# First DeepNorm layer norm: statistics taken in quarters over rotating PSUM banks, and the output projection started per merged tile

A Trainium2 kernel in raw Bass, reviewed for correctness before it was run.

## The reference

~~~python
import math
import jax, jax.numpy as jnp
from jax import lax
import numpy as np
D_MODEL = 1024
BATCH = 1
SEQ = 512
DEPTH = 1
N_META = 16
BLOCK = 128
PAD = BLOCK - N_META
HEAD_DIM = 64
N_HEADS_A = 8
N_KV_A = 2
GROUP_A = N_HEADS_A // N_KV_A
WINDOW = 128
N_HEADS_B = 8
T5_BUCKETS = 32
T5_MAX_DIST = 128
PEER_HEADS = 8
PEER_NKEYS = 128
PEER_EXPERTS = PEER_NKEYS * PEER_NKEYS
PEER_DQ = 256
PEER_TOPK = 16
PEER_CHUNK = 128
LN_EPS = 1e-5
NEG = -1e30
DEEPNORM_ALPHA = (2 * DEPTH) ** 0.25
DEEPNORM_BETA = (8 * DEPTH) ** -0.25
FORGET_BIAS = 3.0
W_QA = N_HEADS_A * HEAD_DIM
W_KA = N_KV_A * HEAD_DIM
W_B = N_HEADS_B * HEAD_DIM
IN_SIZES = (W_QA, W_KA, W_KA, W_B, W_B, W_B, N_HEADS_B, D_MODEL, D_MODEL)
IN_VALUE_COLS = (False, False, True, False, False, True, False, False, False)
IN_COLS = W_QA + 2 * W_KA + 3 * W_B + N_HEADS_B + 2 * D_MODEL
kernel_name = 'hybrid_swa_fox_peer_block'
def layer_norm(x, g, b):
    xf = x.astype(jnp.float32)
    mu = jnp.mean(xf, axis=-1, keepdims=True)
    xc = xf - mu
    var = jnp.mean(xc * xc, axis=-1, keepdims=True)
    y = xc * lax.rsqrt(var + LN_EPS) * g.astype(jnp.float32) + b.astype(jnp.float32)
    return y.astype(x.dtype)
def t5_bucket(n):
    max_exact = T5_BUCKETS // 2
    nf = jnp.maximum(n, 1).astype(jnp.float32)
    large = max_exact + (jnp.log(nf / max_exact) / math.log(T5_MAX_DIST / max_exact)
                         * (T5_BUCKETS - max_exact)).astype(jnp.int32)
    large = jnp.minimum(large, T5_BUCKETS - 1)
    return jnp.where(n < max_exact, n, large)
def sliding_window_attention(q, k, v, sinks, rel_table):
    B, P = q.shape[0], q.shape[1]
    nb = P // BLOCK
    qb = q.reshape(B, nb, BLOCK, N_KV_A, GROUP_A, HEAD_DIM)
    kb = k.reshape(B, nb, BLOCK, N_KV_A, HEAD_DIM)
    vb = v.reshape(B, nb, BLOCK, N_KV_A, HEAD_DIM)
    def with_prev(t):
        prev = jnp.pad(t, ((0, 0), (1, 0), (0, 0), (0, 0), (0, 0)))[:, :-1]
        return jnp.concatenate([prev, t], axis=2)
    kk, vv = with_prev(kb), with_prev(vb)
    s = jnp.einsum('bnqhgd,bnkhd->bnhgqk', qb, kk).astype(jnp.float32) * (HEAD_DIM ** -0.5)
    qi = jnp.arange(BLOCK)[:, None] + BLOCK
    kj = jnp.arange(2 * BLOCK)[None, :]
    dist = qi - kj
    bias = rel_table[t5_bucket(jnp.maximum(dist, 0))]
    bias = bias.reshape(BLOCK, 2 * BLOCK, N_KV_A, GROUP_A).transpose(2, 3, 0, 1).astype(jnp.float32)
    kabs = jnp.arange(nb)[:, None] * BLOCK - BLOCK + kj
    valid = (dist >= 0) & (dist < WINDOW) & (kabs[:, None, :] >= PAD)
    s = jnp.where(valid[None, :, None, None], s + bias, NEG)
    sink = jnp.broadcast_to(
        sinks.reshape(N_KV_A, GROUP_A)[None, None, :, :, None, None].astype(jnp.float32),
        s.shape[:-1] + (1,))
    p = jax.nn.softmax(jnp.concatenate([s, sink], axis=-1), axis=-1)[..., :-1]
    o = jnp.einsum('bnhgqk,bnkhd->bnqhgd', p.astype(v.dtype), vv)
    return o.reshape(B, P, N_HEADS_A * HEAD_DIM)
def forgetting_attention(q, k, v, log_f):
    B, P = q.shape[0], q.shape[1]
    nb = P // BLOCK
    c = jnp.cumsum(log_f, axis=1).transpose(0, 2, 1)
    outs = []
    for n in range(nb):
        q0, q1 = n * BLOCK, (n + 1) * BLOCK
        s = jnp.einsum('bqhd,bkhd->bhqk', q[:, q0:q1], k[:, :q1]).astype(jnp.float32) * (HEAD_DIM ** -0.5)
        s = s + (c[:, :, q0:q1, None] - c[:, :, None, :q1])
        qidx = jnp.arange(q0, q1)[:, None]
        kidx = jnp.arange(q1)[None, :]
        valid = (kidx <= qidx) & (kidx >= PAD)
        p = jax.nn.softmax(jnp.where(valid, s, NEG), axis=-1)
        outs.append(jnp.einsum('bhqk,bkhd->bqhd', p.astype(v.dtype), v[:, :q1]))
    return jnp.concatenate(outs, axis=1).reshape(B, P, N_HEADS_B * HEAD_DIM)
def mixer_sublayer(h, w_in, b_in, sinks, rel_table, w_pa, w_pb, w_o):
    B, L, _ = h.shape
    z = h @ w_in + b_in
    offs = np.cumsum(IN_SIZES)[:-1].tolist()
    qa, ka, va, qb, kb, vb, fb, ga, gb = jnp.split(z, offs, axis=-1)
    def heads(t, n_heads):
        t = jnp.pad(t, ((0, 0), (PAD, 0), (0, 0)))
        return t.reshape(B, PAD + L, n_heads, HEAD_DIM)
    log_f = jnp.pad(jax.nn.log_sigmoid(fb.astype(jnp.float32)), ((0, 0), (PAD, 0), (0, 0)))
    oa = sliding_window_attention(heads(qa, N_HEADS_A), heads(ka, N_KV_A), heads(va, N_KV_A),
                                  sinks, rel_table)[:, PAD:]
    ob = forgetting_attention(heads(qb, N_HEADS_B), heads(kb, N_HEADS_B), heads(vb, N_HEADS_B),
                              log_f)[:, PAD:]
    merged = jax.nn.sigmoid(ga) * (oa @ w_pa) + jax.nn.sigmoid(gb) * (ob @ w_pb)
    return merged @ w_o
def peer_ffn(h, w_q, sub_keys, u, v):
    B, L, D = h.shape
    T = B * L
    n_chunks = -(-T // PEER_CHUNK)
    xt = jnp.pad(h.reshape(T, D), ((0, n_chunks * PEER_CHUNK - T), (0, 0))).reshape(n_chunks, PEER_CHUNK, D)
    K = PEER_TOPK
    def chunk(xc):
        q = (xc @ w_q).reshape(PEER_CHUNK, PEER_HEADS, 2, PEER_DQ // 2)
        sc = jnp.einsum('chpd,hpkd->chpk', q, sub_keys).astype(jnp.float32)
        top_s, top_i = lax.top_k(sc, K)
        cand = top_s[:, :, 0, :, None] + top_s[:, :, 1, None, :]
        best_s, best_flat = lax.top_k(cand.reshape(PEER_CHUNK, PEER_HEADS, K * K), K)
        ia = jnp.take_along_axis(top_i[:, :, 0], best_flat // K, axis=-1)
        ib = jnp.take_along_axis(top_i[:, :, 1], best_flat % K, axis=-1)
        expert = ia * PEER_NKEYS + ib
        g = jax.nn.softmax(best_s, axis=-1).astype(xc.dtype)
        u_sel = u[expert]
        v_sel = v[expert]
        a = jax.nn.gelu(jnp.einsum('cd,chkd->chk', xc, u_sel), approximate=False) * g
        return jnp.einsum('chk,chkd->cd', a, v_sel)
    out = lax.map(chunk, xt)
    return out.reshape(n_chunks * PEER_CHUNK, D)[:T].reshape(B, L, D)
def setup_inputs(seed: int = 0) -> dict:
    key = jax.random.key(seed)
    ks = jax.random.split(key, 24)
    f32 = jnp.float32
    D = D_MODEL
    beta = DEEPNORM_BETA
    nrm = lambda k, shape, s: jax.random.normal(k, shape, f32) * s
    x = nrm(ks[0], (BATCH, SEQ, D), 1.0)
    meta_tokens = nrm(ks[1], (N_META, D), 1.0)
    emb_ln_g = 1.0 + nrm(ks[2], (D,), 0.02)
    emb_ln_b = nrm(ks[3], (D,), 0.02)
    rel_bias = nrm(ks[4], (T5_BUCKETS, N_HEADS_A), 0.5)
    in_keys = jax.random.split(ks[5], len(IN_SIZES))
    w_in = jnp.concatenate(
        [nrm(kk, (DEPTH, D, n), D ** -0.5 * (beta if isv else 1.0))
         for kk, n, isv in zip(in_keys, IN_SIZES, IN_VALUE_COLS)], axis=-1)
    b_in = nrm(ks[6], (DEPTH, IN_COLS), 0.02)
    f0 = W_QA + 2 * W_KA + 3 * W_B
    b_in = b_in.at[:, f0:f0 + N_HEADS_B].add(FORGET_BIAS)
    attn_sinks = nrm(ks[7], (DEPTH, N_HEADS_A), 0.5)
    w_pa = nrm(ks[8], (DEPTH, W_QA, D), W_QA ** -0.5 * beta)
    w_pb = nrm(ks[9], (DEPTH, W_B, D), W_B ** -0.5 * beta)
    w_o = nrm(ks[10], (DEPTH, D, D), D ** -0.5 * beta)
    ln1_g = 1.0 + nrm(ks[11], (DEPTH, D), 0.02)
    ln1_b = nrm(ks[12], (DEPTH, D), 0.02)
    peer_wq = nrm(ks[13], (DEPTH, D, PEER_HEADS * PEER_DQ), D ** -0.5)
    peer_subkeys = nrm(ks[14], (DEPTH, PEER_HEADS, 2, PEER_NKEYS, PEER_DQ // 2), (PEER_DQ // 2) ** -0.5)
    peer_u = nrm(ks[15], (DEPTH, PEER_EXPERTS, D), D ** -0.5 * beta)
    peer_v = nrm(ks[16], (DEPTH, PEER_EXPERTS, D), beta)
    ln2_g = 1.0 + nrm(ks[17], (DEPTH, D), 0.02)
    ln2_b = nrm(ks[18], (DEPTH, D), 0.02)
    return {'x': x, 'meta_tokens': meta_tokens, 'emb_ln_g': emb_ln_g, 'emb_ln_b': emb_ln_b,
            'rel_bias': rel_bias, 'w_in': w_in, 'b_in': b_in, 'attn_sinks': attn_sinks,
            'w_pa': w_pa, 'w_pb': w_pb, 'w_o': w_o, 'ln1_g': ln1_g, 'ln1_b': ln1_b,
            'peer_wq': peer_wq, 'peer_subkeys': peer_subkeys, 'peer_u': peer_u, 'peer_v': peer_v,
            'ln2_g': ln2_g, 'ln2_b': ln2_b}
def reference(x, meta_tokens, emb_ln_g, emb_ln_b, rel_bias, w_in, b_in, attn_sinks, w_pa, w_pb, w_o,
              ln1_g, ln1_b, peer_wq, peer_subkeys, peer_u, peer_v, ln2_g, ln2_b):
    B = x.shape[0]
    meta = jnp.broadcast_to(meta_tokens[None].astype(x.dtype), (B, N_META, D_MODEL))
    h = layer_norm(jnp.concatenate([meta, x], axis=1), emb_ln_g, emb_ln_b)
    for l in range(DEPTH):
        y = mixer_sublayer(h, w_in[l], b_in[l], attn_sinks[l], rel_bias, w_pa[l], w_pb[l], w_o[l])
        h = layer_norm(DEEPNORM_ALPHA * h + y, ln1_g[l], ln1_b[l])
        y = peer_ffn(h, peer_wq[l], peer_subkeys[l], peer_u[l], peer_v[l])
        h = layer_norm(DEEPNORM_ALPHA * h + y, ln2_g[l], ln2_b[l])
    return h[:, N_META:]
_drawn_inputs = setup_inputs
def setup_inputs(seed=0):
    import zlib
    import numpy as np
    out = dict(_drawn_inputs(seed))
    spreads = {}
    factors = {'meta_tokens': 21.143,
     'rel_bias': 3.852,
     'attn_sinks': 64.0,
     'ln2_g': 8.243,
     'ln2_b': 8.334}
    for name, (base, spread) in spreads.items():
        noise = np.random.default_rng([zlib.crc32(name.encode()), seed]).standard_normal(out[name].shape)
        drawn = base * np.exp(spread * noise) if base else spread * noise
        out[name] = __import__('jax').numpy.asarray(drawn.astype(out[name].dtype))
    for name, factor in factors.items():
        out[name] = (out[name] * factor).astype(out[name].dtype)
    return out
~~~

## The kernel before

This version passed the check below.

Parts that the change does not touch are left out, as marked.

~~~python
from contextlib import ExitStack
import numpy as np
import concourse.bass as bass
from concourse import mybir
P = 128
D = 1024
SEQ = 512
META = 16
COLS = SEQ + META
HALF = COLS // 2
KT = D // P
NBLK = SEQ // P
HEADS = 8
HD = 64
NKEYS = 128
TOPK = 16
BUCKETS = 32
EPS = 1e-5
ALPHA = 2.0 ** 0.25
NEG = -1e30
LOWEST = -3.0e38
GATE_SCALE = 2.0 ** 15
RING = 4
N_PROJ = 19
N_MERGE = 24
N_OUT = 8
N_PQ = 16
FIRST_MERGE = N_PROJ
N_GATE = 2 * (KT - 1)
FIRST_MIX = FIRST_MERGE + N_GATE
FIRST_OUT = FIRST_MERGE + N_MERGE
FIRST_PQ = FIRST_OUT + N_OUT
FIRST_U = FIRST_PQ + N_PQ
FIRST_V = FIRST_U + NKEYS
UNITS = 2 * NBLK * HEADS
EXTRA = 16
PARTS = P // EXTRA
DENSE = SEQ - P - EXTRA
LAST = FIRST_V + NKEYS
PADDED = 64
CHUNK = 8
BATCHES = DENSE // CHUNK
STORED = 16
STORES = DENSE // STORED
VGROUP = 8
GATHERS = 7
SLOTS = HEADS * TOPK
MORE = SLOTS // PARTS
COLUMNS = SLOTS + MORE
NEAR, FAR_COLS = 4, 4
CANDS = NEAR * TOPK + (TOPK - NEAR) * FAR_COLS
DECODE = [4, 16, 48, 84]
TURN = [None, 21, 57, 93]
BATCH_AT = [23 + 2 * b for b in range(16)] + [59 + 2 * b for b in range(16)] + [95 + b for b in range(14)]
LOW_BY_ACT = 32
SEARCHES = sorted([(FIRST_PQ + 4 + 2 * h, FIRST_PQ + 5 + 2 * h, 0, h) for h in range(HEADS)] +
# ... lines 57 to 59 left out
UNIT_FIRST = [first for first, _, _, _ in SEARCHES]
UNIT_SECOND = [second for _, second, _, _ in SEARCHES]
DOT, AXPY = 0, 1
HALF_SLOTS = SLOTS // 2
ITEMS = ([(DOT, j) for j in range(HALF_SLOTS)] +
# ... lines 65 to 69 left out
DOTS_DONE = [max(i + 1 for i, it in enumerate(ITEMS) if it == (DOT, j)) for j in range(COLUMNS)]
COEF = 16
# ... lines 72 to 102 left out
AHEAD = 3
ITEMS_AT = [0]
# ... lines 105 to 110 left out
ALU = mybir.AluOpType
ACT = mybir.ActivationFunctionType
AX = mybir.AxisListType
C_ID, C_MASK, C_IOTA, C_IOTA16, C_EPS, C_ONE, C_SUM = 0, 128, 256, 384, 400, 401, 402
C_COLS = 402 + EXTRA
class Chain:
    def __init__(self, eng, sem):
        self.eng, self.sem, self.n, self.past = eng, sem, 0, 0
    def mark(self, ins):
        ins.then_inc(self.sem, 1)
        self.n += 1
    def settle(self):
        self.eng.wait_ge(self.sem, self.n + self.past)
    def settle_apart(self, memset, spare):
        self.settle()
        memset(spare, 0.0)
    def link(self, ins):
        self.mark(ins)
        self.settle()
# ... lines 130 to 148 left out
PAIRED = UNITS // 2
STEPS = [(u, u + 1) for u in range(0, PAIRED, 2)] + [(u,) for u in range(PAIRED, UNITS)]
N_STEPS = len(STEPS)
# ... lines 152 to 157 left out
TILES = [4] * 16 + [2] * 16 + [3, 3, 2, 2, 2, 2, 2, 0] + [0] * 8
def tiles_before(s):
    return sum(TILES[:s])
def slab_ended(s):
    done, before = tiles_before(s + 1) // KT, tiles_before(s) // KT
    return done - 1 if 0 <= s < N_STEPS and done > before else None
def block_ended(s):
    return STEPS[s][-1] // HEADS if 0 <= s < N_STEPS and STEPS[s][-1] % HEADS == HEADS - 1 else None
def build(nc, x, meta, consts, buckets, outside, norm_cols, b_cols, rel_bias, sinks, w_proj, w_merge, w_out,
          w_pq, subkeys, u_exp, v_exp, u_rows, norm_rows, out):
    ctx = ExitStack()
    with ctx:
        def sem(name):
            return ctx.enter_context(nc.semaphore(name))
        def place(stack, **specs):
            return [stack.enter_context(nc.sbuf_tensor(n, s, t)) for n, (s, t) in specs.items()]
# ... lines 174 to 177 left out
        hT_hi, hT_lo = place(ctx, hT_hi=([P, KT, COLS], F32R), hT_lo=([P, KT, COLS], F32R))
        ident = cst[:, C_ID:C_ID + P]
        mask = cst[:, C_MASK:C_MASK + P]
        ones, = place(ctx, ones=([P, P], F32))
# ... lines 182 to 187 left out
        with ExitStack() as s:
            late_gates, = place(s, late_gates=([P, N_GATE // 2, SEQ], F32))
        acc, = place(ctx, acc=([P, KT, SEQ], F32))
        with ExitStack() as s:
            xin, xT = place(s, xin=([P, 5, D], F32), xT=([P, 2, COLS], F32))
            stats, mv, rs = place(s, stats=([P, 5, 12], F32), mv=([P, 5, 2], F32), rs=([P, 4, 5], F32))
        with ExitStack() as s:
            vT, logf = place(s, vT=([P, 5, COLS], F32), logf=([HEADS, 6, COLS], F32))
        with ExitStack() as s:
            oT_hi, oT_lo = place(s, oT_hi=([P, 2, 4, SEQ], F32R), oT_lo=([P, 2, 4, SEQ], F32R))
            with ExitStack() as t:
                kaT, qbT, kbT = place(t, kaT=([P, COLS], F32), qbT=([P, 4, SEQ], F32), kbT=([P, 4, COLS], F32))
                vN, vM = place(t, vN=([P, NBLK, 640], F32), vM=([META, 640], F32))
                ckB, cq = place(t, ckB=([P, HEADS, COLS], F32), cq=([P, NBLK, HEADS], F32))
                pexp, pT, pM = place(t, pexp=([P, 2, COLS], F32), pT=([P, 2, SEQ], F32), pM=([META, 2, 2, P], F32))
                nmax, rsum, sexp, snk = place(t, nmax=([P, UNITS], F32), rsum=([P, 2, UNITS], F32),
                                              sexp=([P, UNITS], F32), snk=([P, 2, HEADS], F32))
                with ExitStack() as v:
                    relb, buck, wrow = place(v, relb=([BUCKETS, HEADS], F32), buck=([BUCKETS, 3 * P], F32),
                                             wrow=([HEADS, 2, 3 * P], F32))
                early_gates, = place(t, early_gates=([P, N_GATE // 2, SEQ], F32))
            gate, mix = place(s, gate=([P, 2, 2, SEQ], F32), mix=([P, 2, 2, SEQ], F32))
            m_hi, m_lo = place(s, m_hi=([P, KT, SEQ], F32R), m_lo=([P, KT, SEQ], F32R))
        with ExitStack() as s:
            diag, unit_h = place(s, diag=([P, 2 * NBLK, P], F32), unit_h=([P, 2, SEQ], F32))
            stats1, mv1, rs1 = place(s, stats1=([P, NBLK, 12], F32), mv1=([P, NBLK, 2], F32), rs1=([P, 5, NBLK], F32))
        with ExitStack() as s:
            h_row, y_row = place(s, h_row=([P, D], F32), y_row=([P, D], F32))
            y_more, = place(s, y_more=([P, D], F32))
            dots, coef, idx, g_row = place(s, dots=([P, COLUMNS], F32), coef=([P, COLUMNS], F32),
                                           idx=([P, COLUMNS], U32), g_row=([P, COLUMNS], F32))
            idx_last, = place(s, idx_last=([P, SLOTS], U32))
            keys, best, gsum = place(s, keys=([P, 2, SLOTS], F32), best=([P, 2, SLOTS], F32), gsum=([P, 3, HEADS], F32))
            iabT, gT_hi, gT_lo, iota_h = place(s, iabT=([P, P // CHUNK, 2, CHUNK], F16), gT_hi=([P, P], F16),
                                                   gT_lo=([P, P], F32), iota_h=([P, NKEYS, 2], F16))
            stats2, mv2, rs2 = place(s, stats2=([P, NBLK, 12], F32), mv2=([P, NBLK, 2], F32), rs2=([P, 5, NBLK], F32))
            with ExitStack() as t:
                now, rest, cand, topv = place(t, now=([P, 2, 2, NKEYS], F32), rest=([P, 2 * NKEYS], F32),
                                              cand=([P, CANDS], F32), topv=([P, 2, TOPK], F32))
                topi, flat, pos = place(t, topi=([P, 2, 2, SLOTS], U32), flat=([P, 2, SLOTS], U32), pos=([P, 4, SLOTS], U32))
                posh, far, toph, iota_t = place(t, posh=([P, 4, SLOTS], F16), far=([P, SLOTS], F16), toph=([P, 2, SLOTS, 2], F16),
                                           iota_t=([P, TOPK, TOPK], F16))
            with ExitStack() as t:
                gel_in, = place(t, gel_in=([P, RING, DENSE], F32))
            place(s, top_space=([P, 2904], F32))
            gelu, = place(s, gelu=([P, RING, DENSE], F32))
            with ExitStack() as t:
                sk_raw, sk_hi, sk_lo = place(t, sk_raw=([P, 2 * HEADS, NKEYS], F32),
                                             sk_hi=([P, 2 * HEADS, NKEYS], F32R), sk_lo=([P, 2 * HEADS, NKEYS], F32R))
                pq_hi, pq_lo, sc = place(t, pq_hi=([P, 2, SEQ], F32R), pq_lo=([P, 2, SEQ], F32R), sc=([P, 2, SEQ], F32))
            gat, = place(s, gat=([P, GATHERS, D], F32))
            with ExitStack() as t:
                hotAB, hotG_hi, hotG_lo = place(
                    t, hotAB=([P, 2, CHUNK, NKEYS, 2], F16),
                    hotG_hi=([P, 2, CHUNK // 2, NKEYS, 2], F16), hotG_lo=([P, 2, CHUNK // 2, NKEYS, 2], F16))
                gates, = place(t, gates=([P, 2, NKEYS, STORED], F32))
            with ExitStack() as t:
                act_t, act_hi, act_lo = place(t, act_t=([P, RING, DENSE], F32), act_hi=([P, RING, DENSE], F32R),
                                              act_lo=([P, RING, DENSE], F32R))
                gate_even, _, gate_odd = place(t, gate_even=([P, STORES, VGROUP * STORED], F32),
                                               gate_pad=([P, PADDED], F32),
                                               gate_odd=([P, STORES, VGROUP * STORED], F32))
                gate_in = (gate_even, gate_odd)
        h_more = acc[:, :, 0:P]
        eq = y_more[:, :].bitcast(F16).rearrange("p (h j i) -> p h j i", h=HEADS, i=TOPK)
        psS = ctx.enter_context(nc.psum_tensor("psS", [P, 2, 2 * SEQ], F32))
        psT = ctx.enter_context(nc.psum_tensor("psT", [P, 2 * SEQ], F32))
        psO = ctx.enter_context(nc.psum_tensor("psO", [P, 2, SEQ], F32))
        banks = [psS[:, 0, 0:SEQ], psS[:, 0, SEQ:], psS[:, 1, 0:SEQ], psS[:, 1, SEQ:],
                 psT[:, 0:SEQ], psT[:, SEQ:], psO[:, 0, :], psO[:, 1, :]]
        def out_bank(m):
            return (m + 4) % KT
        wide = [psS[:, 0, :], psS[:, 1, :], psT[:, :], psO[:, :, :].rearrange("p o q -> p (o q)")]
        w_dram = nc.dram_tensor("w_dram", [P, HEADS, 3 * P], F32).ap()
        c_dram = nc.dram_tensor("c_dram", [HEADS, COLS], F32).ap()
        sc_dram = nc.dram_tensor("sc_dram", [NBLK, P, 2 * HEADS * NKEYS], F32).ap()
        gelu_dram = nc.dram_tensor("gelu_dram", [NKEYS, P, DENSE], F32).ap()
        gates_dram = nc.dram_tensor("gates_dram", [NKEYS // VGROUP, P, STORES, VGROUP * STORED], F32).ap()
        idx_dram = nc.dram_tensor("idx_dram", [EXTRA, SLOTS], U32).ap()
        g_dram = nc.dram_tensor("g_dram", [EXTRA, SLOTS], F32).ap()
        v_rows = v_exp.rearrange("b a d -> (b a) d")
        cst_in, bias_in, x_in, keys_in = sem("cst_in"), sem("bias_in"), [sem(f"x_in{t}") for t in range(5)], sem("keys_in")
        landed = [sem(f"landed{r}") for r in range(RING)]
        hi_done, lo_done, slab_used = sem("hi_done"), sem("lo_done"), sem("slab_used")
        std_done, norm_done, turned, xT_done, hT_hi_done, hT_lo_done = (
            sem("std_done"), sem("norm_done"), sem("turned"), sem("xT_done"), sem("hT_hi_done"), sem("hT_lo_done"))
        evacuated = sem("evacuated")
        z_done, soft_done, c_done, c_out, ck_in, c_turned = (
            sem("z_done"), sem("soft_done"), sem("c_done"), sem("c_out"), sem("ck_in"), sem("c_turned"))
        w_mm, w_done, w_stored, biasA_in = sem("w_mm"), sem("w_done"), sem("w_stored"), sem("biasA_in")
        v_turned, v_ready = sem("v_turned"), sem("v_ready")
        s_mm, nmax_done, exp_done, p_done, p_turned, pT_done, pM_done = (
            sem("s_mm"), sem("nmax_done"), sem("exp_done"), sem("p_done"), sem("p_turned"), sem("pT_done"), sem("pM_done"))
        pv_mm, o_hi_done, o_lo_done = sem("pv_mm"), sem("o_hi_done"), sem("o_lo_done")
        gate_in_done = sem("gate_in_done")
        gate_done, mix_done, m_hi_done, m_lo_done = sem("gate_done"), sem("mix_done"), sem("m_hi_done"), sem("m_lo_done")
        r_done, h_done = sem("r_done"), sem("h_done")
        r_turned, r_stats_done, var1_done, std1_done = sem("r_turned"), sem("r_stats_done"), sem("var1_done"), sem("std1_done")
        rs1_done, diag_done, shift_done, spread_done, unit_done = (
            sem("rs1_done"), sem("diag_done"), sem("shift_done"), sem("spread_done"), sem("unit_done"))
# ... lines 288 to 328 left out
        def split_hi(act, n):
            act.wait_ge(landed[n % RING], 16 * (n // RING + 1))
            if n >= RING:
                act.wait_ge(slab_used, n - RING + 1)
            nc.scalar.activation(hi[:, n % RING, :], raw[:, n % RING, :], ACT.Copy).then_inc(hi_done, 1)
        def split_lo(dve, n):
# ... lines 335 to 353 left out
        def _(sp):
# ... lines 355 to 366 left out
            for n in range(RING, LAST):
# ... lines 368 to 392 left out
                if v == 20:
                    sp.wait_ge(slab_used, FIRST_V)
                    sp.dma_start(gain_shift[:, :, :].rearrange("p r d -> p (r d)"),
                                 norm_rows.rearrange("r d -> (r d)").partition_broadcast(P)).then_inc(rows_in, 16)
# ... lines 397 to 431 left out
        def _(act):
# ... lines 433 to 452 left out
            for b in range(NBLK + 1):
                act.wait_ge(v_turned, b + 1)
                if b < NBLK:
                    nc.scalar.activation(vN[:, b, :], psS[:, b % 2, 0:640], ACT.Copy).then_inc(v_ready, 1)
                else:
                    nc.scalar.activation(vM[:, :], psT[0:META, 0:640], ACT.Copy).then_inc(v_ready, 1)
            for s in range(N_STEPS + 4):
# ... lines 460 to 472 left out
                if v is not None:
                    act.wait_ge(slab_used, FIRST_MERGE + v + 1)
                    tile = N_PROJ + 8 * (v % 2) + v // 2
                    nc.scalar.activation(gate_input(v), psS[:, v % 2, SEQ:], ACT.Identity,
# ... lines 477 to 496 left out
            for m in range(KT):
# ... lines 498 to 503 left out
                else:
                    for j in range(3):
                        n = FIRST_MIX + m + j
                        split_hi(act, n + AHEAD)
                        if j < 2:
                            act.wait_ge(slab_used, n + 1)
                            nc.scalar.activation(gate[:, m % 2, j, :], psS[:, m % 2, j * SEQ:(j + 1) * SEQ], ACT.Sigmoid,
                                                 bias=bcol[:, N_PROJ + 8 * j + m:N_PROJ + 8 * j + m + 1]).then_inc(gate_done, 1)
                act.wait_ge(mix_done, m + 1)
                nc.scalar.activation(m_hi[:, m, :], mix[:, m % 2, 0, :], ACT.Copy).then_inc(m_hi_done, 1)
            for m in range(N_OUT):
                split_hi(act, FIRST_OUT + m + AHEAD)
            act.wait_ge(var1_done, 1)
            nc.scalar.activation(rs1[:, 0, :], mv1[:, :, 1], ACT.Sqrt, bias=eps).then_inc(std1_done, 1)
            act.wait_ge(rs1_done, 1)
            for t in range(NBLK):
                nc.scalar.activation(diag[:, NBLK + t, :], ident, ACT.Copy, scale=rs1[:, 4, t:t + 1]).then_inc(shift_done, 1)
            for k in range(KT):
                act.wait_ge(unit_done, k + 1)
# ... lines 523 to 529 left out
            for q in range(N_PQ + 1):
                if q < N_PQ:
                    n = FIRST_PQ + q
                    split_hi(act, n + AHEAD)
                    act.wait_ge(slab_used, n + 1)
                    if q >= 2:
                        act.wait_ge(sc_mm, q - 1)
                    nc.scalar.activation(pq_hi[:, q % 2, :], pq_bank(q), ACT.Copy).then_inc(pq_hi_done, 1)
                if q >= 1:
                    act.wait_ge(sc_mm, q)
                    if q >= 3:
                        act.wait_ge(sc_out[(q - 1) % 2], 16 * ((q - 1) // 2))
                    nc.scalar.activation(sc[:, (q - 1) % 2, :], banks[4 + (q - 1) % 4], ACT.Copy).then_inc(sc_done, 1)
            def gate_exp(t):
                act.wait_ge(less_done, t + 1)
# ... lines 545 to 596 left out
            for s in range(2 * NKEYS):
                v = s - NKEYS
                if v + AHEAD >= 0 and v + AHEAD < NKEYS:
                    w = v + AHEAD
                    act.wait_ge(act_done, w + 1)
                    if w >= RING:
                        act.wait_ge(slab_used, FIRST_V + w - RING + 1)
                    nc.scalar.activation(act_hi[:, w % RING, :], act_t[:, w % RING, :], ACT.Copy).then_inc(ahi_done, 1)
                if s < NKEYS:
                    act.wait_ge(slab_used, FIRST_U + s + 1)
                    if s >= RING:
                        act.wait_ge(gelu_out[s % RING], 16 * (s // RING))
                    nc.scalar.activation(gelu[:, s % RING, :], banks[s % RING][:, 0:DENSE], ACT.Gelu).then_inc(gelu_done, 1)
                if s + RING < 2 * NKEYS:
                    split_hi(act, FIRST_U + s + RING)
# ... lines 612 to 618 left out
                if s in TURN:
                    act.wait_ge(idx_turned, TURN.index(s))
                    nc.scalar.activation(gT_hi[:, :], banks[5][:, 0:P], ACT.Copy, scale=GATE_SCALE).then_inc(gT_hi_done, 1)
                if (stored_chunks + 1) * (STORED // CHUNK) <= evacuated_batches:
                    store_chunk(stored_chunks)
# ... lines 624 to 641 left out
        def _(dve):
            own = Chain(dve, dve_step)
            V = nc.vector
# ... lines 645 to 680 left out
            for n in range(N_PROJ):
                split_lo(dve, n + AHEAD)
                dve.wait_ge(slab_used, n + 1)
                bias = bcol[:, n:n + 1]
                def halves(v):
# ... lines 686 to 692 left out
                if 1 <= n <= 4 or 7 <= n <= 10:
                    dst = (qaT[:, n - 1, :] if n <= 4 else qbT[:, n - 7, :])
                    V.tensor_scalar(dst, psS[:, n % 2, 0:SEQ], bias, HD ** -0.5, ALU.add, ALU.mult).then_inc(evacuated, 1)
                else:
                    dst = kaT[:, :] if n == 5 else vT[:, 0, :] if n == 6 else (
# ... lines 698 to 718 left out
            for s in range(N_STEPS + 4):
# ... lines 720 to 731 left out
                if s < N_STEPS:
                    u, count = STEPS[s][0], len(STEPS[s])
                    window, n, h, tile, half = unit_of(u)
                    L = width_of(u)
                    S = psS[:, s % 2, 0:count * L].rearrange("p (g k) -> p g k", g=count)
# ... lines 737 to 762 left out
                if last_step:
                    for v, first in placed(s - 1):
                        probs = pexp[:, (s - 1) % 2, first:first + width_of(v)]
                        ins = V.tensor_scalar(probs, probs, rsum[:, 1, v:v + 1], None, ALU.mult)
                    ins.then_inc(p_done, 1)
                v = slab_ended(s - 1)
                if v is not None:
                    split_lo(dve, FIRST_MERGE + v + AHEAD)
                w = block_ended(s - 3)
                if w is not None:
                    dve.wait_ge(o_hi_done, w + 1)
                    cols = slice((w % NBLK) * P, (w % NBLK + 1) * P)
                    V.tensor_tensor(oT_lo[:, w // NBLK, :, cols], psO[:, w % 2, :].rearrange("p (t q) -> p t q", t=4),
                                    oT_hi[:, w // NBLK, :, cols].bitcast(F32), ALU.subtract).then_inc(o_lo_done, 1)
            for m in range(KT):
                last = FIRST_MIX + m if m < KT - 1 else FIRST_OUT - 1
                for n in range(FIRST_MIX + m, last + 1):
                    split_lo(dve, n + AHEAD)
                dve.wait_ge(slab_used, last + 1)
                dve.wait_ge(gate_done, 2 * m + 2)
                if m >= 2:
                    dve.wait_ge(m_hi_done, m - 1)
                for j in range(2):
                    own.mark(V.tensor_tensor(mix[:, m % 2, j, :], banks[4 + 2 * (m % 2) + j], gate[:, m % 2, j, :], ALU.mult))
                own.settle()
                V.tensor_tensor(mix[:, m % 2, 0, :], mix[:, m % 2, 0, :], mix[:, m % 2, 1, :], ALU.add).then_inc(mix_done, 1)
                dve.wait_ge(m_hi_done, m + 1)
                V.tensor_tensor(m_lo[:, m, :], mix[:, m % 2, 0, :], m_hi[:, m, :].bitcast(F32),
                                ALU.subtract).then_inc(m_lo_done, 1)
            def half_stats(c):
                dve.wait_ge(r_turned, c + 1)
                for t in range(NBLK):
                    ins = V.bn_stats(stats1[:, t, 6 * c:6 * c + 6], banks[4 + t])
                    if t < NBLK - 1:
                        own.mark(ins)
                ins.then_inc(r_stats_done, 1)
                dve.wait_ge(r_stats_done, c + 1)
            for m in range(KT):
                split_lo(dve, FIRST_OUT + m + AHEAD)
                own.link(V.tensor_tensor(acc[:, m, :], hT_hi[:, m, 0:SEQ].bitcast(F32), hT_lo[:, m, 0:SEQ].bitcast(F32),
                                         ALU.add))
                dve.wait_ge(slab_used, FIRST_OUT + m + 1)
                V.scalar_tensor_tensor(acc[:, m, :], acc[:, m, :], ALPHA, psS[:, m % 2, 0:SEQ],
                                       ALU.mult, ALU.add).then_inc(r_done, 1)
                if m == KT // 2 + 1:
                    half_stats(0)
            half_stats(1)
            for t in range(NBLK):
                own.mark(V.bn_aggr(mv1[:, t, :], stats1[:, t, :]))
            own.settle()
            V.tensor_copy(rs1[:, 1, :], mv1[:, :, 1]).then_inc(var1_done, 1)
            dve.wait_ge(var1_done, 1)
            dve.wait_ge(std1_done, 1)
            own.link(V.reciprocal(rs1[:, 3, :], rs1[:, 0, :]))
            newton(rs1[:, 3, :], rs1[:, 1, :], rs1[:, 2, :])
            V.scalar_tensor_tensor(rs1[:, 4, :], mv1[:, :, 0], -1.0, rs1[:, 3, :], ALU.mult, ALU.mult).then_inc(rs1_done, 1)
            for t in range(NBLK):
                V.tensor_scalar(diag[:, t, :], ident, rs1[:, 3, t:t + 1], None, ALU.mult).then_inc(diag_done, 1)
            dve.wait_ge(spread_done, 2)
            for k in range(KT + 1):
                if k < KT:
                    own.link(V.tensor_tensor(acc[:, k, :], acc[:, k, :], banks[1], ALU.mult))
                    if k >= 2:
                        dve.wait_ge(h_done, k - 1)
                    V.tensor_tensor(unit_h[:, k % 2, :], acc[:, k, :], banks[3], ALU.add).then_inc(unit_done, 1)
                if k >= 1:
                    dve.wait_ge(h_done, k)
                    V.tensor_tensor(hT_lo[:, k - 1, 0:SEQ], acc[:, k - 1, :], hT_hi[:, k - 1, 0:SEQ].bitcast(F32),
                                    ALU.subtract).then_inc(hT_lo_done, 1)
            dve.wait_ge(sk_hi_done, 1)
            V.tensor_tensor(sk_lo[:, :, :], sk_raw[:, :, :], sk_hi[:, :, :].bitcast(F32), ALU.subtract).then_inc(sk_done, 1)
            def top_first(k):
# ... lines 835 to 843 left out
                for p in range(2):
                    own.mark(V.max_index(topi[:, t % 2, p, first], topv[:, p, 0:8], now[:, r, p, :]))
                    ins = V.match_replace(rest[:, p * NKEYS:(p + 1) * NKEYS], topv[:, p, 0:8], now[:, r, p, :], LOWEST)
                    if p == 0:
                        own.mark(ins)
                    else:
                        ins.then_inc(now_used, 1)
                dve.wait_ge(now_used, k + 1)
                own.settle_apart(V.memset, spare[:, :])
# ... lines 853 to 900 left out
            def decode(t, p):
# ... lines 902 to 918 left out
                else:
                    ins.then_inc(decoded, 1)
            def gate_weights(t):
                dve.wait_ge(g_exp_done, t + 1)
# ... lines 923 to 928 left out
                if 0 < t < NBLK - 1:
                    ins.then_inc(g_done, 1)
                    return
                number = keys[:, 0, :] if t == 0 else rest[:, 0:SLOTS]
# ... lines 933 to 1012 left out
            for s in range(2 * NKEYS):
# ... lines 1014 to 1016 left out
                if 0 <= v + AHEAD < NKEYS:
# ... lines 1018 to 1029 left out
                    V.tensor_tensor(act_t[:, w % RING, :].rearrange("p (q t) -> p q t", t=STORED),
                                    gel_in[:, w % RING, :].rearrange("p (q t) -> p q t", t=STORED),
                                    gate_in[g % 2][:, :, at:at + STORED], ALU.mult).then_inc(act_done, 1)
                if 0 <= v + 2 < NKEYS:
                    w = v + 2
                    dve.wait_ge(ahi_done, w + 1)
                    if w >= RING:
                        dve.wait_ge(slab_used, FIRST_V + w - RING + 1)
                    V.tensor_tensor(act_lo[:, w % RING, :], act_t[:, w % RING, :], act_hi[:, w % RING, :].bitcast(F32),
                                    ALU.subtract).then_inc(alo_done, 1)
# ... lines 1040 to 1096 left out
        def _(pe):
            mm, turn = nc.tensor.matmul, nc.tensor.transpose
            def slab(n, slot, out_ap, x_h, x_l, ks, ends=(True, True)):
                for a, (k, kx) in enumerate(ks):
                    wh, wl = slab_parts(slot, k)
# ... lines 1102 to 1111 left out
            for k in range(KT):
# ... lines 1113 to 1116 left out
                turn(psS[:, k % 2, SEQ:COLS], xin[0:META, NBLK, k * P:(k + 1) * P],
                     ident[0:META, 0:META]).then_inc(turned, 1)
            pe.wait_ge(bias_in, 64)
            mm(psO[0:HEADS, 0, 0:3 * P], relb[:, :], buck[:, :], start=True, stop=True).then_inc(w_mm, 1)
            pe.wait_ge(xT_done, KT)
            for n in range(N_PROJ):
# ... lines 1123 to 1127 left out
                else:
                    for b in range(2):
# ... lines 1130 to 1136 left out
                        last = slab(n, n % RING, psS[:, n % 2, b * SEQ:b * SEQ + HALF], lambda k: hT_hi[:, k, half],
                                    lambda k: hT_lo[:, k, half], all_k)
                last.then_inc(slab_used, 1)
                if n == 6:
                    pe.wait_ge(c_done, 1)
# ... lines 1142 to 1168 left out
            for s in range(-1, N_STEPS + 2):
# ... lines 1170 to 1183 left out
                for done in range(tiles_before(max(s, 0)), tiles_before(s + 1)):
# ... lines 1185 to 1191 left out
                    if k == KT - 1:
                        last.then_inc(slab_used, 1)
                if 1 <= s <= N_STEPS:
                    pe.wait_ge(p_done, s)
                    if s >= 2:
                        pe.wait_ge(pT_done, s - 1)
                        pe.wait_ge(pM_done, max(1, meta_count(s - 2)))
                    at = at_meta = 0
                    for _, c, width, b in pieces_at(s - 1):
                        src = pexp[:, (s - 1) % 2, c:c + width]
                        if b is None:
                            last = turn(psT[0:META, SEQ + at_meta:SEQ + at_meta + P], src, ident)
                            at_meta += P
                        else:
                            last = turn(psT[:, at:at + P], src, ident)
                            at += P
                    last.then_inc(p_turned, 1)
                if s >= 2:
                    pe.wait_ge(pT_done, s - 1)
                    pe.wait_ge(pM_done, max(1, meta_count(s - 2)))
                    at = at_meta = 0
                    for u in STEPS[s - 2]:
                        window, n, h, tile, half = unit_of(u)
                        w = u // HEADS
                        if w >= 2 and h == 0:
                            pe.wait_ge(o_hi_done, w - 1)
                            pe.wait_ge(o_lo_done, w - 1)
# ... lines 1219 to 1221 left out
                        for a, (_, _, b) in enumerate(pieces):
                            ends = dict(start=a == 0, stop=a == len(pieces) - 1)
                            if b is None:
                                last = mm(dst, vM[:, f:f + HD], pM[:, s % 2, at_meta, :], **ends)
                                at_meta += 1
                            else:
                                last = mm(dst, vN[:, b, f:f + HD], pT[:, s % 2, at:at + P], **ends)
                                at += P
                    last.then_inc(pv_mm, 1)
            pe.wait_ge(o_lo_done, 2 * NBLK)
            for m in range(KT):
                for j in (range(3) if m == KT - 1 else (2,)):
                    n = FIRST_MIX + m + (j if m == KT - 1 else 0)
                    pe.wait_ge(lo_done, n + 1)
                    if j < 2:
                        last = slab(n, n % RING, psS[:, m % 2, j * SEQ:(j + 1) * SEQ], tokens, tokens_lo, all_k)
                    else:
                        if m >= 2:
                            pe.wait_ge(mix_done, m - 1)
                        for e in range(2):
                            last = slab(n, n % RING, banks[4 + 2 * (m % 2) + e], lambda k: oT_hi[:, e, k, :],
                                        lambda k: oT_lo[:, e, k, :], [(4 * e + k, k) for k in range(4)])
                    last.then_inc(slab_used, 1)
            pe.wait_ge(ones_set, 1)
            def turn_sum(k):
                pe.wait_ge(r_done, k + 1)
                if k == KT // 2:
                    pe.wait_ge(r_stats_done, 1)
                for t in range(NBLK):
                    at = k % (KT // 2) * P
                    last = turn(banks[4 + t][:, at:at + P], acc[:, k, t * P:(t + 1) * P], ident)
                if k % (KT // 2) == KT // 2 - 1:
                    last.then_inc(r_turned, 1)
            pe.wait_ge(gate_done, 2 * KT)
            for m in range(N_OUT):
                n = FIRST_OUT + m
                pe.wait_ge(lo_done, n + 1)
                pe.wait_ge(m_lo_done, KT)
                if m >= 2:
                    pe.wait_ge(r_done, m - 1)
                slab(n, n % RING, psS[:, m % 2, 0:SEQ], lambda k: m_hi[:, k, :], lambda k: m_lo[:, k, :],
                     all_k).then_inc(slab_used, 1)
                if m >= 1:
                    turn_sum(m - 1)
            turn_sum(KT - 1)
            for part, (done, bank) in enumerate(((diag_done, 1), (shift_done, 3))):
                pe.wait_ge(done, NBLK)
                for t in range(NBLK):
                    last = mm(banks[bank][:, t * P:(t + 1) * P], ones[:, :], diag[:, part * NBLK + t, :],
                              start=True, stop=True)
                last.then_inc(spread_done, 1)
            for q in range(3):
                pe.wait_ge(lo_done, FIRST_PQ + q + 1)
            for k in range(KT):
                pe.wait_ge(hT_lo_done, KT + k + 1)
                for q in range(3):
                    n = FIRST_PQ + q
                    last = slab(n, n % RING, pq_bank(q), tokens, tokens_lo, [(k, k)], ends=(k == 0, k == KT - 1))
                    if k == KT - 1:
                        last.then_inc(slab_used, 1)
            for q in range(3, N_PQ + 1):
                if q < N_PQ:
                    n = FIRST_PQ + q
                    pe.wait_ge(lo_done, n + 1)
                    if q >= 4:
                        pe.wait_ge(pq_lo_done, q - 1 if q >= 6 else q - 3)
                    slab(n, n % RING, pq_bank(q), tokens, tokens_lo, all_k).then_inc(slab_used, 1)
                for c in ((0, 1) if q == 3 else (2, 3) if q == 4 else (q - 1,)):
                    pe.wait_ge(sk_done, 1)
# ... lines 1291 to 1293 left out
                    for t in range(NBLK):
                        toks = slice(t * P, (t + 1) * P)
                        last = split_product(banks[4 + c % 4][:, toks], pq_hi[:, c % 2, toks], pq_lo[:, c % 2, toks],
                                             sk_hi[:, c, :], sk_lo[:, c, :], True, True)
                    last.then_inc(sc_mm, 1)
# ... lines 1299 to 1302 left out
            def gate_matrices(b):
# ... lines 1304 to 1308 left out
                for c in range(CHUNK):
                    dst = banks[4 + 2 * r + c // 4][:, (c % 4) * P:(c % 4 + 1) * P]
                    q, s = c // 2, c % 2
                    mm(dst, hotAB[:, r, q, :, s], hotG_hi[:, r, q, :, s], start=True, stop=False)
                    last = mm(dst, hotAB[:, r, q, :, s], hotG_lo[:, r, q, :, s], start=False, stop=True)
                last.then_inc(G_mm, 1)
            def turn_keys(t):
# ... lines 1316 to 1320 left out
                turn(banks[4][:, P:2 * P], keys[:, 1, :], ident)
                turn(banks[5][:, 0:P], best[:, t % 2, :], ident).then_inc(idx_turned, 1)
            pe.wait_ge(sc_done, N_PQ)
            batch = 0
            for s in range(NKEYS):
                n = FIRST_U + s
                pe.wait_ge(lo_done, n + 1)
                if s >= RING:
                    pe.wait_ge(gelu_done, s - RING + 1)
                slab(n, n % RING, banks[s % RING][:, 0:DENSE], dense, dense_lo, all_k).then_inc(slab_used, 1)
                if s == 0:
                    for k in range(KT):
# ... lines 1333 to 1343 left out
            for v in range(NKEYS):
# ... lines 1345 to 1363 left out
                if v < NKEYS - 1:
                    last.then_inc(slab_used, 1)
            for k in range(KT):
                pe.wait_ge(y_added, max(k + 1, 6))
# ... lines 1368 to 1392 left out
def kernel(x, meta_tokens, emb_ln_g, emb_ln_b, rel_bias, w_in, b_in, attn_sinks, w_pa, w_pb, w_o,
# ... lines 1394 to 1431 left out
    for name, v in ins.items():
        v = np.ascontiguousarray(v)
        arrays[f"in_{name}"] = v
        args.append(nc.dram_tensor(f"in_{name}", v.shape, mybir.dt.from_np(v.dtype), kind="ExternalInput").ap())
    out = nc.dram_tensor("out_0", (SEQ, D), F32, kind="ExternalOutput").ap()
# ... lines 1437 to 1440 left out
~~~

## The change

The layer norm after the mixer needs token-row mean and variance, which come from transposing each residual tile into PSUM and running `bn_stats`. The change takes these statistics per pair of tiles instead of per four, so most of the work hides under the output projection and only one small quarter is left after it. A `sum_bank` map rotates the quarters over banks 4/5, 6/7, 1/3 and 4/5 so that transposes rarely wait for the reads. The first output slab also starts as soon as each merged tile is split, instead of waiting for all eight.

~~~diff
--- before.py
+++ after.py
@@ -209,9 +209,9 @@
             gate, mix = place(s, gate=([P, 2, 2, SEQ], F32), mix=([P, 2, 2, SEQ], F32))
             m_hi, m_lo = place(s, m_hi=([P, KT, SEQ], F32R), m_lo=([P, KT, SEQ], F32R))
         with ExitStack() as s:
             diag, unit_h = place(s, diag=([P, 2 * NBLK, P], F32), unit_h=([P, 2, SEQ], F32))
-            stats1, mv1, rs1 = place(s, stats1=([P, NBLK, 12], F32), mv1=([P, NBLK, 2], F32), rs1=([P, 5, NBLK], F32))
+            stats1, mv1, rs1 = place(s, stats1=([P, NBLK, 24], F32), mv1=([P, NBLK, 2], F32), rs1=([P, 5, NBLK], F32))
         with ExitStack() as s:
             h_row, y_row = place(s, h_row=([P, D], F32), y_row=([P, D], F32))
             y_more, = place(s, y_more=([P, D], F32))
             dots, coef, idx, g_row = place(s, dots=([P, COLUMNS], F32), coef=([P, COLUMNS], F32),
@@ -256,8 +256,10 @@
         banks = [psS[:, 0, 0:SEQ], psS[:, 0, SEQ:], psS[:, 1, 0:SEQ], psS[:, 1, SEQ:],
                  psT[:, 0:SEQ], psT[:, SEQ:], psO[:, 0, :], psO[:, 1, :]]
         def out_bank(m):
             return (m + 4) % KT
+        def sum_bank(c, t):
+            return banks[((4, 5), (6, 7), (1, 3), (4, 5))[c][t // 2]]
         wide = [psS[:, 0, :], psS[:, 1, :], psT[:, :], psO[:, :, :].rearrange("p o q -> p (o q)")]
         w_dram = nc.dram_tensor("w_dram", [P, HEADS, 3 * P], F32).ap()
         c_dram = nc.dram_tensor("c_dram", [HEADS, COLS], F32).ap()
         sc_dram = nc.dram_tensor("sc_dram", [NBLK, P, 2 * HEADS * NKEYS], F32).ap()
@@ -788,26 +790,27 @@
                 V.tensor_tensor(mix[:, m % 2, 0, :], mix[:, m % 2, 0, :], mix[:, m % 2, 1, :], ALU.add).then_inc(mix_done, 1)
                 dve.wait_ge(m_hi_done, m + 1)
                 V.tensor_tensor(m_lo[:, m, :], mix[:, m % 2, 0, :], m_hi[:, m, :].bitcast(F32),
                                 ALU.subtract).then_inc(m_lo_done, 1)
-            def half_stats(c):
+            def quarter_stats(c):
                 dve.wait_ge(r_turned, c + 1)
                 for t in range(NBLK):
-                    ins = V.bn_stats(stats1[:, t, 6 * c:6 * c + 6], banks[4 + t])
+                    ins = V.bn_stats(stats1[:, t, 6 * c:6 * c + 6],
+                                     sum_bank(c, t)[:, t % 2 * (SEQ // 2):(t % 2 + 1) * (SEQ // 2)])
                     if t < NBLK - 1:
                         own.mark(ins)
                 ins.then_inc(r_stats_done, 1)
-                dve.wait_ge(r_stats_done, c + 1)
             for m in range(KT):
                 split_lo(dve, FIRST_OUT + m + AHEAD)
                 own.link(V.tensor_tensor(acc[:, m, :], hT_hi[:, m, 0:SEQ].bitcast(F32), hT_lo[:, m, 0:SEQ].bitcast(F32),
                                          ALU.add))
+                if m >= 3 and m % 2 == 1:
+                    quarter_stats((m - 3) // 2)
                 dve.wait_ge(slab_used, FIRST_OUT + m + 1)
                 V.scalar_tensor_tensor(acc[:, m, :], acc[:, m, :], ALPHA, psS[:, m % 2, 0:SEQ],
                                        ALU.mult, ALU.add).then_inc(r_done, 1)
-                if m == KT // 2 + 1:
-                    half_stats(0)
-            half_stats(1)
+            quarter_stats(3)
+            dve.wait_ge(r_stats_done, 4)
             for t in range(NBLK):
                 own.mark(V.bn_aggr(mv1[:, t, :], stats1[:, t, :]))
             own.settle()
             V.tensor_copy(rs1[:, 1, :], mv1[:, :, 1]).then_inc(var1_done, 1)
@@ -1244,24 +1247,27 @@
                     last.then_inc(slab_used, 1)
             pe.wait_ge(ones_set, 1)
             def turn_sum(k):
                 pe.wait_ge(r_done, k + 1)
-                if k == KT // 2:
+                if k == KT - 2:
                     pe.wait_ge(r_stats_done, 1)
                 for t in range(NBLK):
-                    at = k % (KT // 2) * P
-                    last = turn(banks[4 + t][:, at:at + P], acc[:, k, t * P:(t + 1) * P], ident)
-                if k % (KT // 2) == KT // 2 - 1:
+                    at = (t % 2 * 2 + k % 2) * P
+                    last = turn(sum_bank(k // 2, t)[:, at:at + P], acc[:, k, t * P:(t + 1) * P], ident)
+                if k % 2 == 1:
                     last.then_inc(r_turned, 1)
             pe.wait_ge(gate_done, 2 * KT)
             for m in range(N_OUT):
                 n = FIRST_OUT + m
                 pe.wait_ge(lo_done, n + 1)
-                pe.wait_ge(m_lo_done, KT)
                 if m >= 2:
                     pe.wait_ge(r_done, m - 1)
-                slab(n, n % RING, psS[:, m % 2, 0:SEQ], lambda k: m_hi[:, k, :], lambda k: m_lo[:, k, :],
-                     all_k).then_inc(slab_used, 1)
+                for k in range(KT):
+                    if m == 0:
+                        pe.wait_ge(m_lo_done, k + 1)
+                    last = slab(n, n % RING, psS[:, m % 2, 0:SEQ], lambda k: m_hi[:, k, :], lambda k: m_lo[:, k, :],
+                                [(k, k)], ends=(k == 0, k == KT - 1))
+                last.then_inc(slab_used, 1)
                 if m >= 1:
                     turn_sum(m - 1)
             turn_sum(KT - 1)
             for part, (done, bank) in enumerate(((diag_done, 1), (shift_done, 3))):
~~~

## The check

The check is the build for the chip, then a run in the instruction-level simulator with its race detector on. The run must end, and the outputs must be finite and agree with the reference within bounds. The ways it can end:

A. it passes
B. a data race: two accesses to the same memory (SBUF, PSUM or DRAM) that nothing orders, a PSUM bank conflict among them
C. a semaphore race: a wait that different increments can meet, or an increment or clear that is not ordered with a wait and can change what the wait sees
D. deadlock or hang: instructions wait on each other for ever, whether the build finds the cycle, the simulator stops, or the run times out
E. NaN or inf turns up in an output or on the way
F. wrong values: finite, but they differ from the reference by more than the check allows
G. a read of memory that was never written or still holds another tile's data, or an access out of bounds
H. the build refuses the kernel: no space, an operand or instruction that the hardware rules do not allow, or a check of the builder such as low-precision accumulation
I. the chip stops the program with an error

## The review, before the run

**Bank layout of the turned sums.** `turn_sum` writes at `(t % 2 * 2 + k % 2) * P`. For t even, the pair k=2c, 2c+1 fills columns 0–255; for t odd it fills 256–511. `quarter_stats` reads `t % 2 * 256 : (t % 2 + 1) * 256` of the same `sum_bank(c, t)`. Every column read was written, and no two (t, k) pairs of a quarter share columns.

**Banks 4–7, first use.** Their last readers are the DVE `mix` products for m=6 (banks 4, 5) and m=7 (banks 6, 7). PE now waits `m_lo_done` only inside slab 0, but it reaches `k + 1 = 8` before slab 0 ends. `turn_sum(0)` comes after slab 1, so these reads are over.

**Banks 1 and 3 (new use, c=2).** Earlier readers include, on ACT, the attention-time `Identity` reads of `psS[:, v % 2, SEQ:]` and the m=7 sigmoid on bank 3. `pe.wait_ge(gate_done, 2 * KT)` follows all of them in ACT order. Output slabs use `psS[:, m % 2, 0:SEQ]`, which is banks 0 and 2 only, so no open accumulation group shares a bank with a transpose. The `spread` matmuls reuse 1 and 3 after `diag_done`, which DVE signals after waiting `r_stats_done` at 4.

**Banks 4/5, second use (c=3).** `turn_sum(6)` waits `r_stats_done >= 1`, the last `bn_stats` of quarter 0. The three earlier reads are before it in DVE order, the same reliance the old code had. Transposes of k=7 follow in PE order.

**Bank 0 under the earlier start of slab 0.** Its readers are the attention scores, closed by `pe.wait_ge(o_lo_done, 2 * NBLK)`. The m=7 gate products sit in banks 2 and 3, covered by `gate_done` at 16.

**Counts and progress.** `r_turned` rises at k=1, 3, 5, 7, four in all, against waits of 1 to 4.
- DVE m=3 needs `turn_sum(1)`, issued after slab 2, which needs `r_done` 2; DVE has given 3.
- DVE m=5 needs `turn_sum(3)` and `r_done` 4; it has given 5.
- DVE m=7 needs `turn_sum(5)` and `r_done` 6; it has given 7.
- The last quarter needs `r_done` 8, given inside the loop.

`split_lo` for slab FIRST_OUT+m+3 precedes each stats call, so PE never lacks weights. There is no cycle.

**m_hi/m_lo.** `m_lo_done >= k + 1` implies `m_hi_done >= k + 1`, because DVE waits for it before the subtraction. Slabs m≥1 follow slab 0 in PE order. Per-k calls with `ends=(k == 0, k == KT - 1)` match the form already used in the query projection, and the accumulation stays one group.

**DVE ordering.** The per-quarter wait is gone, but the quarters write disjoint slices of `stats1`, and `dve.wait_ge(r_stats_done, 4)` stands before `bn_aggr`. Only DVE increments this semaphore, in order. `own` marks in `quarter_stats` are counted and settled by the next `link` or `settle`. The `acc[:, m, :]` sum is linked before the stats run, so the later multiply-add still reads settled data.

**SBUF.** `stats1` grows from 192 to 384 bytes per partition. The scope ends near 8.7 KB, inside the 16 KB of the dead `oT_hi`, whose PE reads precede `r_turned` 1. In the later scope the range falls in `y_more`, as before. No space problem.

**Numerics.** Eight 3-value partials instead of four go to `bn_aggr`; the counts are equal (256 per quarter). Only last-bit changes result, though a near tie in the expert top-k could in principle flip.

**Least trust.** The reuse of banks 1, 3, 4 and 5 within one phase deserves the least trust. The omitted lines could also hold another wait on `r_turned` or `r_stats_done` with an old count, though the visible code shows none.

Chances: A 0.90, B 0.04, C 0.01, D 0.015, E 0.005, F 0.015, G 0.005, H 0.008, I 0.002.

Forecast: A.

## The result

The version passed the check. It also gave the right result on a Trainium2 chip.

## An earlier try

An earlier version of this change failed with a data race:

~~~text
PsumBankConflict: PSUM bank conflict (core 0): DVE READ(psT) and the earlier PE WRITE(psT) both use PSUM bank 4, partitions 0-31, and nothing orders them: the earlier instruction is PE instruction #1895 and engine DVE is only synchronized with PE instructions through #1870. Two engines may not access one 2048-byte PSUM bank within the same 32-partition quadrant at the same time, reads included and whether or not their bytes overlap (here partitions 0-127 on PE and 0-127 on DVE): the bank is one single-ported RAM per partition and the hardware does not arbitrate. On trn2 the NEFF runs to completion and NRT reports TRAINIUM_NC_ERROR_TYPE_PSUM_COLLISION (NRT_EXEC_COMPLETED_WITH_ERR, code 1004), a colliding read can return corrupted data and a colliding Activation or DVE write is mostly dropped; measured for every pairing of a PE write, an Activation read or write and a DVE read or write in one block, clean across quadrants and across banks. Order the two with a semaphore wait, or put them on different banks. (neuron-cc's scheduler fences such pairs, in a pass concourse does not run; Tile serializes the accesses to each PSUM bank.)
[cut]
~~~

From that version to this one:

~~~diff
--- before.py
+++ after.py
@@ -251,18 +251,20 @@
         h_more = acc[:, :, 0:P]
         eq = y_more[:, :].bitcast(F16).rearrange("p (h j i) -> p h j i", h=HEADS, i=TOPK)
         psS = ctx.enter_context(nc.psum_tensor("psS", [P, 2, 2 * SEQ], F32))
         psT = ctx.enter_context(nc.psum_tensor("psT", [P, 2 * SEQ], F32))
         psO = ctx.enter_context(nc.psum_tensor("psO", [P, 2, SEQ], F32))
         banks = [psS[:, 0, 0:SEQ], psS[:, 0, SEQ:], psS[:, 1, 0:SEQ], psS[:, 1, SEQ:],
                  psT[:, 0:SEQ], psT[:, SEQ:], psO[:, 0, :], psO[:, 1, :]]
         def out_bank(m):
             return (m + 4) % KT
+        def sum_bank(c, t):
+            return banks[((4, 5), (6, 7), (1, 3), (4, 5))[c][t // 2]]
         wide = [psS[:, 0, :], psS[:, 1, :], psT[:, :], psO[:, :, :].rearrange("p o q -> p (o q)")]
         w_dram = nc.dram_tensor("w_dram", [P, HEADS, 3 * P], F32).ap()
         c_dram = nc.dram_tensor("c_dram", [HEADS, COLS], F32).ap()
         sc_dram = nc.dram_tensor("sc_dram", [NBLK, P, 2 * HEADS * NKEYS], F32).ap()
         gelu_dram = nc.dram_tensor("gelu_dram", [NKEYS, P, DENSE], F32).ap()
         gates_dram = nc.dram_tensor("gates_dram", [NKEYS // VGROUP, P, STORES, VGROUP * STORED], F32).ap()
         idx_dram = nc.dram_tensor("idx_dram", [EXTRA, SLOTS], U32).ap()
         g_dram = nc.dram_tensor("g_dram", [EXTRA, SLOTS], F32).ap()
         v_rows = v_exp.rearrange("b a d -> (b a) d")
@@ -787,19 +789,19 @@
                 own.settle()
                 V.tensor_tensor(mix[:, m % 2, 0, :], mix[:, m % 2, 0, :], mix[:, m % 2, 1, :], ALU.add).then_inc(mix_done, 1)
                 dve.wait_ge(m_hi_done, m + 1)
                 V.tensor_tensor(m_lo[:, m, :], mix[:, m % 2, 0, :], m_hi[:, m, :].bitcast(F32),
                                 ALU.subtract).then_inc(m_lo_done, 1)
             def quarter_stats(c):
                 dve.wait_ge(r_turned, c + 1)
                 for t in range(NBLK):
                     ins = V.bn_stats(stats1[:, t, 6 * c:6 * c + 6],
-                                     banks[4 + t][:, c % 2 * (SEQ // 2):(c % 2 + 1) * (SEQ // 2)])
+                                     sum_bank(c, t)[:, t % 2 * (SEQ // 2):(t % 2 + 1) * (SEQ // 2)])
                     if t < NBLK - 1:
                         own.mark(ins)
                 ins.then_inc(r_stats_done, 1)
             for m in range(KT):
                 split_lo(dve, FIRST_OUT + m + AHEAD)
                 own.link(V.tensor_tensor(acc[:, m, :], hT_hi[:, m, 0:SEQ].bitcast(F32), hT_lo[:, m, 0:SEQ].bitcast(F32),
                                          ALU.add))
                 if m >= 3 and m % 2 == 1:
                     quarter_stats((m - 3) // 2)
@@ -1240,23 +1242,23 @@
                         if m >= 2:
                             pe.wait_ge(mix_done, m - 1)
                         for e in range(2):
                             last = slab(n, n % RING, banks[4 + 2 * (m % 2) + e], lambda k: oT_hi[:, e, k, :],
                                         lambda k: oT_lo[:, e, k, :], [(4 * e + k, k) for k in range(4)])
                     last.then_inc(slab_used, 1)
             pe.wait_ge(ones_set, 1)
             def turn_sum(k):
                 pe.wait_ge(r_done, k + 1)
-                if k >= KT // 2 and k % 2 == 0:
-                    pe.wait_ge(r_stats_done, k // 2 - 1)
+                if k == KT - 2:
+                    pe.wait_ge(r_stats_done, 1)
                 for t in range(NBLK):
-                    at = k % (KT // 2) * P
-                    last = turn(banks[4 + t][:, at:at + P], acc[:, k, t * P:(t + 1) * P], ident)
+                    at = (t % 2 * 2 + k % 2) * P
+                    last = turn(sum_bank(k // 2, t)[:, at:at + P], acc[:, k, t * P:(t + 1) * P], ident)
                 if k % 2 == 1:
                     last.then_inc(r_turned, 1)
             pe.wait_ge(gate_done, 2 * KT)
             for m in range(N_OUT):
                 n = FIRST_OUT + m
                 pe.wait_ge(lo_done, n + 1)
                 if m >= 2:
                     pe.wait_ge(r_done, m - 1)
                 for k in range(KT):
~~~

## Which parts matter

Each of these was run through the same check:

- the change without its part at lines 1248 to 1263 (from `if k == KT // 2:`) of the kernel before: deadlocked ("DeadlockException: Deadlock detected! / simulate(): machine quiescent with 21 timeline(s) still parked — deadlock: /   core 0 I-1270: parked on SemWait { wait: SyncWait { sync_type: semaphore, id: 149, ant_name: Some("r_done"), wait_mode: sem_ge_imm, wait_value: Some(8), wait_reg: None }, receive_overhead_ns: 8 }")

## Why

**The dangerous pair is a quarter's reads against the next quarter's first transposes.** On the vector engine, `quarter_stats(c)` runs in trip m = 2c+3, after that trip's `own.link` and before its `.then_inc(r_done, 1)`. On PE, the next quarter opens with `turn_sum(2c+2)`, which waits `pe.wait_ge(r_done, k + 1)`, that is 2c+3. The increment it needs comes from trip m = 2c+2, before the stats. So for c = 0, 1, 2 no semaphore holds those transposes back until the reads end. Only different banks keep them apart.

`sum_bank` gives them different banks:
- Quarter 0 reads banks 4 and 5 while k=2 writes 6 and 7.
- Quarter 1 reads 6 and 7 while k=4 writes 1 and 3.
- Quarter 2 reads 1 and 3 while k=6 writes 4 and 5.

**The earlier try supports this.** It kept `banks[4 + t]` for every quarter and separated the quarters only by column halves. It waited on `r_stats_done` only from k=4, and for `k // 2 - 1`. That gave 1 at k=4 and 2 at k=6, one quarter short of the reads at risk, and nothing at k=2. The tool reported a DVE read against an unordered PE write in bank 4, "whether or not their bytes overlap". Disjoint columns were no defence; the rotation removed the conflict.

**Banks 4/5 come back at k=6.** `if k == KT - 2: pe.wait_ge(r_stats_done, 1)` orders this after quarter 0. The wait for `r_done` at 7 also follows quarter 0 in vector order, since quarter 0 stands in trip 3. Whether the explicit wait could be dropped was not run.

**Banks 1/3 are free at that time.** The output slabs accumulate in `psS[:, m % 2, 0:SEQ]`, banks 0 and 2. The last gate reads of banks 1, 2 and 3 precede, in scalar-engine order, the increment that `pe.wait_ge(gate_done, 2 * KT)` waits for. The later spread matmuls into 1 and 3 wait on `diag_done`, which follows `dve.wait_ge(r_stats_done, 4)`. Choosing banks 0 and 2 instead would have put transposes over a slab result that the vector engine has still to read (not run).

**The two engines must agree on the pace.** The reduced run kept the new vector code with the old PE code and deadlocked. The old PE code raises `r_turned` only after k=3 and k=7. By the code, in trip m=3 the vector engine stands at `quarter_stats(0)`, waiting for `r_turned` at 1, with three `r_done` increments given. PE, further on after slab 4, stands at the head of `turn_sum(3)`, waiting for `r_done` at 4. The fourth increment lies below the vector engine's wait, and the `r_turned` increment lies below PE's wait.

With the change, the counts are met: `r_turned` 1, 2, 3 need `r_done` 2, 4, 6, and trips 3, 5, 7 have already given 3, 5, 7.

The one parked wait printed is on `r_done` at 8. By this count PE would stop at 4, so that wait probably belongs to a line left out. With `r_done` stuck at 3 it could not be met either.

**The early start of slab 0.** `pe.wait_ge(m_lo_done, k + 1)` precedes each k, and the vector engine waits `m_hi_done` before writing that `m_lo`. The flags `ends=(k == 0, k == KT - 1)` keep one accumulation group. A wait of `k` instead of `k + 1` would let PE read an unfinished `m_lo` tile (not run).

**The statistics.** Each quarter writes its own six columns of the widened `stats1`, and all four are waited for before `bn_aggr`. The outputs agreed with the reference.

**Not settled.** No run isolates the slab 0 change, the wider `stats1` or the choice of banks 1 and 3. The reduced run removed the whole PE part at once.

## On a chip

This version also gave the right result on a Trainium2 chip, so the bank rotation held there too. The Trainium skill's page "PSUM — Partial Sum Buffer" says the hardware does not arbitrate collisions, and that near the edge of an overlap a read can be wrong without an error being raised. One right chip result is therefore weaker evidence of order than the race detector together with the bank count; it shows nothing of timings that did not occur in it.

## The review in hindsight

The forecast was right. Two steps decided it: going through the banks of the quarters with their earlier users, and the progress count "DVE m=3 needs `turn_sum(1)`, issued after slab 2, which needs `r_done` 2; DVE has given 3". The reduced run confirms that this count matters, since with the old PE pace the same wait cannot be met.

One thing was left unsaid. The bank paragraphs look at first uses, the new use of banks 1 and 3, the second use of 4/5, and bank 0. Going bank by bank covers the adjacent quarters without naming them, but the paragraphs do not state the closest pair: k=2 against quarter 0, k=4 against quarter 1, k=6 against quarter 2. Those are ordered by no semaphore and are safe only because adjacent quarters sit in different banks. By the code, the earlier try left these pairs unordered in the same banks; the tool message names bank 4 but not the quarter. Comparing `pe.wait_ge(r_done, k + 1)` at even k with the place of `quarter_stats` before that trip's `r_done` increment would have shown it.

The phrase "Eight 3-value partials" rests on a layout of the `bn_stats` output that the visible code does not show; nothing hung on it.

## What to carry to other kernels

When a PSUM handoff is cut into smaller pieces so that two engines overlap, list for each piece which bank one engine reads and which bank the other may already write, and find the semaphore between them. Disjoint columns of one bank do not count as separation; where the bank is the same, check that the wait counts up to the last read at risk. When the consumer's waits become finer, count the producer's increments at the same grain, because a producer left at the old pace can make a cycle.
